# A change to a kernel

A Trainium2 kernel in Tile. Each change is traced through the code before it is run; then its result is given, and at the end why.

## The inputs

From the reference program:

~~~python
D_MODEL = 2048
BATCH = 1
SEQ = 512
DEPTH = 1
D_MIX = D_MODEL
GLA_HEADS = 4
GLA_DK = 64
GLA_DV = 128
GLA_GATE_RANK = 16
GLA_GATE_NORMALIZER = 16.0
HGRN_HEADS = 4
HGRN_DK = 128
HGRN_DV = 128
MLA_HEADS = 8
MLA_Q_RANK = 512
MLA_KV_RANK = 512
MLA_NOPE = 128
MLA_ROPE = 64
MLA_DV = 128
ROPE_THETA = 10000.0
D_FF = -(-8 * D_MODEL // (3 * 256)) * 256
CHUNK = 64
Q_BLOCK = 128
EPS = 1e-6
IN_SIZES = (
    GLA_HEADS * GLA_DK,
    GLA_HEADS * GLA_DK,
    GLA_HEADS * GLA_DV,
    GLA_GATE_RANK,
    GLA_HEADS * GLA_DV,
    HGRN_HEADS * HGRN_DK,
    HGRN_HEADS * HGRN_DK,
    HGRN_HEADS * HGRN_DV,
    HGRN_HEADS * HGRN_DV,
    MLA_Q_RANK,
    MLA_KV_RANK,
    MLA_ROPE,
)
D_IN = sum(IN_SIZES)
kernel_name = "hybrid_gla_hgrn2_mla_sandwich_trunk"
_first_inputs = setup_inputs
_narrow_inputs = setup_inputs
~~~

The reference program's inputs, by name, type and shape:

~~~text
x: float32 [1, 512, 2048]
positions: int32 [1, 512]
attn_pre_norm: float32 [1, 2048]
w_in: float32 [1, 2048, 4688]
gla_gate_w2: float32 [1, 16, 256]
gla_gate_b: float32 [1, 256]
gla_out_norm: float32 [1, 128]
hgrn_lb_logits: float32 [1, 512]
hgrn_out_norm: float32 [1, 128]
mla_q_norm: float32 [1, 512]
mla_wq_b: float32 [1, 512, 1536]
mla_kv_norm: float32 [1, 512]
mla_wkv_b: float32 [1, 512, 2048]
mla_out_norm: float32 [1, 1024]
w_out: float32 [1, 2048, 2048]
attn_post_norm: float32 [1, 2048]
ffn_pre_norm: float32 [1, 2048]
w_gate: float32 [1, 2048, 5632]
w_up: float32 [1, 2048, 5632]
w_down: float32 [1, 5632, 2048]
ffn_post_norm: float32 [1, 2048]
~~~

## The kernel

This version passes the check below. Parts that the changes do not touch are left out, as marked.

~~~python
from contextlib import ExitStack
import numpy as np
import concourse.bass as bass
import concourse.tile as tile
from concourse import mybir
F32 = mybir.dt.float32
F32R = mybir.dt.float32r
I32 = mybir.dt.int32
U8 = mybir.dt.uint8
AF = mybir.ActivationFunctionType
ALU = mybir.AluOpType
PSUM = bass.MemoryType.PSUM
P = 128
S = 512
D = 2048
KT = D // P
DFF = 5632
FT = DFF // P
EPS = 1e-6
NTT = S // P
NU = 62
NMIX = 15
NEXT = 22
NR = 3
NHU = 30
NEA = 8
NPRE = 26
NUNIT = FT
NLAST = 6
NPOOL = 16
NWARM = 8
LEVELS = (64, 32, 16, 8, 4, 2, 1)
O_GQ, O_GK, O_GV, O_GLOW, O_GOUT = 0, 256, 512, 1024, 1040
O_HQ, O_HF, O_HI, O_HOUT = 1552, 2064, 2576, 3088
O_QC, O_KVC, O_KPE = 3600, 4112, 4624
C_PRE, C_POST, C_FFN = 0, 16, 32
C_MQ, C_MKV, C_MO = 48, 52, 56
C_GO, C_HO, C_LB, C_GB = 64, 65, 66, 70
C_INVF, C_SGN = 72, 73
NCC = 74
TWO_PI = 2.0 * np.pi
M23 = float(1.5 * 2 ** 23)
M34 = float(1.5 * 2 ** 34)
def _bits12(v):
    m, e = np.frexp(v)
    return float(np.ldexp(np.floor(m * 4096.0), e - 12))
CW1 = _bits12(TWO_PI)
CW2 = _bits12(TWO_PI - CW1)
CW3 = float(np.float32(TWO_PI - CW1 - CW2))
class Net:
    def __init__(self, tc, t, out):
        self.tc = tc
        self.nc = tc.nc
        self.t = t
        self.out = out
        self.uid = 0
    def nm(self, s):
        self.uid += 1
        return f"{s}{self.uid}"
    def u(self, dt=F32):
        return self.U.tile([P, 512], dt, tag="u", name=self.nm("u"))
    def mx(self, dt=F32):
        return self.M.tile([P, 512], dt, tag="m", name=self.nm("m"))
    def sm(self, n=4, dt=F32):
        return self.C.tile([P, 8], dt, tag="small", name=self.nm("sm"), bufs=20)[:, :n]
    def acc(self):
        return self.PA.tile([P, 512], F32, tag="acc", name=self.nm("acc"))
    def aux(self):
        return self.PX.tile([P, 512], F32, tag="aux", name=self.nm("aux"))
    def hp(self, off=40000):
        return self.tc.high_priority(off)
    def wload(self, src, n=1024):
        st = self.R.tile([P, 1024], F32, tag="ws", name=self.nm("ws"), bufs=NR)[:, :n]
        self.nc.sync.dma_start(st, src)
        return st
    def whi(self, st, n=1024):
        h = self.R.tile([P, 1024], F32R, tag="wh", name=self.nm("wh"), bufs=NR)[:, :n]
        self.nc.scalar.activation(h, st, AF.Copy)
        return h
    def wlo(self, st, h, n=1024, pool=0):
        nc = self.nc
        lo = self.R.tile([P, 1024], F32R, tag="wl", name=self.nm("wl"), bufs=NR)[:, :n]
        d = n - pool
        nc.vector.tensor_tensor(lo[:, :d], st[:, :d], h[:, :d], op=ALU.subtract)
        if pool:
            nc.gpsimd.tensor_tensor(lo[:, d:], st[:, d:], h[:, d:], op=ALU.subtract)
        return lo
    def wsplit(self, src, n=1024):
        with self.hp():
            st = self.wload(src, n)
            h = self.whi(st, n)
            return h, self.wlo(st, h, n)
    def mm3(self, ps, ah, al, bh, bl, start, stop):
        mm = self.nc.tensor.matmul
        mm(ps, lhsT=ah, rhs=bh, start=start, stop=False)
        mm(ps, lhsT=ah, rhs=bl, start=False, stop=False)
        mm(ps, lhsT=al, rhs=bh, start=False, stop=stop)
    def split(self, src, hi=None, lo=None, alloc=None):
        alloc = alloc or self.u
        hi = alloc(F32R) if hi is None else hi
        lo = alloc(F32R) if lo is None else lo
        self.nc.scalar.activation(hi, src, AF.Copy)
        self.nc.vector.tensor_tensor(lo, src, hi, op=ALU.subtract)
        return hi, lo
    def gemm_fm(self, w, blk, xs, evac, ps=None):
        nk = len(xs)
        ps = ps or [self.acc(), self.acc()]
        for kc in range(nk // 4):
            wh, wl = self.wsplit(w[blk, kc])
            for k4 in range(4):
                k = kc * 4 + k4
                xh, xl = xs[k]
                for c in range(2):
                    sl = slice(k4 * 256 + c * P, k4 * 256 + (c + 1) * P)
                    self.mm3(ps[c], wh[:, sl], wl[:, sl], xh, xl, k == 0, k == nk - 1)
        with self.hp():
            for c in range(2):
                evac(c, ps[c])
    def gemm_tm(self, w, blk, xs, evac):
        nk = len(xs)
        ps = [self.acc() for _ in range(NTT)]
        for kc in range(nk // 2):
            wh, wl = self.wsplit(w[blk, kc])
            for k2 in range(2):
                k = kc * 2 + k2
                xh, xl = xs[k]
                ws = slice(k2 * 512, (k2 + 1) * 512)
                for tt in range(NTT):
                    ts = slice(tt * P, (tt + 1) * P)
                    self.mm3(ps[tt], xh[:, ts], xl[:, ts], wh[:, ws], wl[:, ws],
                             k == 0, k == nk - 1)
        with self.hp():
            for tt in range(NTT):
                evac(tt, ps[tt])
    def rstd(self, ss, n, cols, eng=None):
# ... lines 136 to 146 left out
        for _ in range(3):
            eng.tensor_tensor(w, y, y, op=ALU.mult)
            eng.tensor_tensor(w, w, v, op=ALU.mult)
            if eng is nc.vector:
                eng.scalar_tensor_tensor(y, w, 1.5, y, op0=ALU.add, op1=ALU.mult)
            else:
                eng.tensor_scalar(w, w, 1.5, None, op0=ALU.add)
                eng.tensor_tensor(y, y, w, op=ALU.mult)
        return y
    def colsum(self, sqs, ps=None):
        ps = self.aux()[:, :NTT] if ps is None else ps
        for tt in range(NTT):
            for i, sq in enumerate(sqs):
                self.nc.tensor.matmul(ps[:, tt:tt + 1], lhsT=sq[:, tt * P:(tt + 1) * P],
                                      rhs=self.one, start=i == 0, stop=i == len(sqs) - 1)
        return ps
    def bcast(self, r):
        ps = self.aux()
        for tt in range(NTT):
            self.nc.tensor.matmul(ps[:, tt * P:(tt + 1) * P],
                                  lhsT=r[:, tt:tt + 1].broadcast_to([P, P]),
                                  rhs=self.ident, start=True, stop=True)
        return ps
    def colrms(self, sqs, n):
        return self.rstd(self.colsum(sqs), n, NTT)
    def run(self, ctx):
        tc, nc, t = self.tc, self.nc, self.t
        E = ctx.enter_context
        self.C = E(tc.tile_pool(name="cst", bufs=1))
        self.R = E(tc.tile_pool(name="ring", bufs=1))
        self.U = E(tc.tile_pool(name="uni", bufs=NU))
        self.PA = E(tc.tile_pool(name="pacc", bufs=4, space=PSUM))
        self.PX = E(tc.tile_pool(name="paux", bufs=4, space=PSUM))
        nc.scalar.preload_act_table_set("natural_log_exp_and_others")
        self.consts()
        with tc.tile_pool(name="mix", bufs=NMIX) as self.M:
            c = lambda shape, dt, name: self.M.tile(shape, dt, name=name, bufs=1)
# ... lines 184 to 190 left out
        with tc.tile_pool(name="ec", bufs=1, reuse_waits="tile") as self.EC:
            self.wout()
        with tc.tile_pool(name="ext", bufs=NEXT, reuse_waits="tile") as self.M:
            self.down()
    def consts(self):
        nc, t = self.nc, self.t
        c = lambda shape, dt, name: self.C.tile(shape, dt, name=name)
        self.col = c([P, NCC], F32, "col")
        with self.hp():
            nc.sync.dma_start(self.col, t["cols"])
        self.ident = c([P, P], F32, "ident")
        self.one = c([P, 1], F32, "one")
        nc.gpsimd.memset(self.one, 1.0)
        self.lmask = c([P, 7 * 64], U8, "lmask")
    def g(self, i):
        return self.col[:, i:i + 1]
    def load_xk(self, k):
        nc, t = self.nc, self.t
        with self.hp():
            st = self.mx()
            nc.sync.dma_start(st, t["xT"][k])
            xh, xl = self.u(F32R), self.u(F32R)
            nc.scalar.activation(xh, st, AF.Copy, scale=self.g(C_PRE + k))
            nc.vector.scalar_tensor_tensor(xl, st, self.g(C_PRE + k), xh,
                                           op0=ALU.mult, op1=ALU.subtract)
            self.x.append((xh, xl))
        if k == 0:
            self.xss = st
            nc.scalar.activation(st, st, AF.Square)
        else:
            nc.scalar.activation(st, st, AF.Square)
            (nc.vector if k % 2 else nc.gpsimd).tensor_tensor(self.xss, self.xss, st, op=ALU.add)
    def wfirst(self, src):
        nc = self.nc
        r = [self.R.tile([P, 1024], dt, tag=tag, name=self.nm(tag), bufs=NR)
             for dt, tag in ((F32, "ws"), (F32R, "wh"), (F32R, "wl"))]
        for k in range(4):
            st, h, lo = (v[:, k * 256:(k + 1) * 256] for v in r)
            if k == 0:
                self.load_xk(0)
            with self.hp():
                nc.sync.dma_start(st, src[:, k * 256:(k + 1) * 256])
                nc.scalar.activation(h, st, AF.Copy)
                nc.vector.tensor_tensor(lo, st, h, op=ALU.subtract)
            if k:
                self.load_xk(k)
        return r[1], r[2]
    def first_blocks(self, w, evac):
# ... lines 239 to 243 left out
        for i in range(NWARM):
            nc.tensor.matmul(wp, lhsT=wz[:, :P], rhs=wz, start=True, stop=True)
        ps = [[self.acc(), self.acc()] for _ in range(2)]
        for kc in range(KT // 4):
            for b in range(2):
                if kc == 0 and b == 0:
                    wh, wl = self.wfirst(w[b, kc])
                else:
                    wh, wl = self.wsplit(w[b, kc])
                if b == 1 and kc < 3:
                    for k in range(kc * 4 + 4, kc * 4 + 8):
                        self.load_xk(k)
                for k4 in range(4):
                    k = kc * 4 + k4
                    xh, xl = self.x[k]
                    for c in range(2):
                        sl = slice(k4 * 256 + c * P, k4 * 256 + (c + 1) * P)
                        self.mm3(ps[b][c], wh[:, sl], wl[:, sl], xh, xl, k == 0, k == KT - 1)
        nc.sync.dma_start(self.ident, t["ident"])
        self.rx = self.C.tile([P, NTT], F32, name="rx")
# ... lines 264 to 275 left out
    def mixer(self):
        nc, t = self.nc, self.t
        wf, wt = t["wf"], t["wt"]
        def scaled(dst, fn=None, mul=None):
            def ev(c, ps):
                o = self.u()
                dst.append(o)
                if mul is None:
                    nc.vector.tensor_tensor(o, ps, self.rbx, op=ALU.mult)
                else:
                    nc.vector.scalar_tensor_tensor(o, ps, mul, self.rbx,
                                                   op0=ALU.mult, op1=ALU.mult)
                if fn is not None:
                    nc.scalar.activation(o, o, fn)
            return ev
        def tokmaj(dst, fn=AF.Copy):
            def ev(tt, ps):
                o = self.u()
                dst.append(o)
                nc.scalar.activation(o, ps, fn, scale=self.rx[:, tt:tt + 1])
            return ev
        hf, hq, hi, gk, gq, gv, qc, kvc = ([] for _ in range(8))
# ... lines 298 to 304 left out
        def hgrn(h):
            k, b = self.hgrn_prep(h, hf[h])
            yield
            yield from self.gla_group(hq[h], k, b, 1.0, [(hi, h, 0, P, 4 + h)], done)
        def gla(p):
            b = self.gla_prep(p, kpe)
            yield
            yield from self.gla_group(gq[p], gk[p], b, 1.0 / 16.0,
                                      [(gv, 2 * p, 0, 64, 2 * p),
                                       (gv, 2 * p + 1, 64, 128, 2 * p + 1)], done)
        def weave(*gens):
            gens = list(gens)
            while gens:
                for g in list(gens):
                    if next(g, 0) == 0:
                        gens.remove(g)
# ... lines 321 to 346 left out
        qn = [self.split(x) for x in qc]
        def finish():
            for idx, o, r in done:
                sg = gates[2 + idx // 4]
                hs = slice(idx % 4 * P, (idx % 4 + 1) * P)
                for c in range(NTT):
                    cs = slice(c * P, (c + 1) * P)
                    nc.vector.scalar_tensor_tensor(o[:, cs], o[:, cs], r[:, c:c + 1],
                                                   sg[c][:, hs], op0=ALU.mult, op1=ALU.mult)
                y[idx] = o
# ... lines 357 to 363 left out
    def prep_lb(self):
        nc = self.nc
        lg = self.col[:, C_LB:C_LB + 4]
        c = lambda n: self.C.tile([P, 4], F32, name=n)
# ... lines 368 to 379 left out
    def softlog(self, src, bias=0.0):
        nc = self.nc
        l = self.mx()
        nc.scalar.activation(l, src, AF.Abs, bias=bias)
        nc.scalar.activation(l, l, AF.Exp, scale=-1.0)
        nc.scalar.activation(l, l, AF.Ln, bias=1.0)
        return l
    def scan(self, lg):
        b = self.mx()
        self.nc.vector.tensor_tensor_scan(b, self.rmask, lg, 0.0, op0=ALU.mult, op1=ALU.add)
        return b
    def hgrn_prep(self, h, x):
        nc = self.nc
        l = self.softlog(x)
        nc.vector.scalar_tensor_tensor(x, x, 0.0, l, op0=ALU.min, op1=ALU.subtract)
        nc.vector.tensor_scalar(x, x, self.lbc[:, h:h + 1], None, op0=ALU.add)
        l2 = self.softlog(x, self.lbn[:, h:h + 1])
        nc.vector.scalar_tensor_tensor(l, x, self.lba[:, h:h + 1], l2, op0=ALU.max, op1=ALU.add)
        b = self.scan(l)
        nc.scalar.activation(x, l, AF.Exp)
        nc.vector.tensor_scalar(x, x, -1.0, 1.0, op0=ALU.mult, op1=ALU.add)
        return x, b
    def low80(self):
        nc, t = self.nc, self.t
        ps = self.acc()
        for kc in range(2):
            wh, wl = self.wsplit(t["w80"][kc], 640)
            for k8 in range(8):
                k = kc * 8 + k8
                sl = slice(k8 * 80, (k8 + 1) * 80)
                self.mm3(ps[:80, :], wh[:, sl], wl[:, sl], *self.x[k], k == 0, k == KT - 1)
        o = self.u()
        with self.hp():
            nc.vector.tensor_tensor(o[:80], ps[:80], self.rbx[:80], op=ALU.mult)
        return o
    def gla_prep(self, p, low):
        nc = self.nc
        ps = self.aux()
        nc.tensor.matmul(ps, lhsT=self.w2[64:80, p * P:(p + 1) * P], rhs=low[64:80, :],
                         start=True, stop=True)
        z = self.mx()
        nc.scalar.activation(z, ps, AF.Identity, bias=self.g(C_GB + p))
        l = self.softlog(z)
        nc.vector.scalar_tensor_tensor(z, z, 0.0, l, op0=ALU.min, op1=ALU.subtract)
        return self.scan(z)
    def gla_group(self, q, k, b, esc, heads, done):
# ... lines 426 to 428 left out
        A = []
        for (_, _, p0, p1, _) in heads:
# ... lines 431 to 442 left out
        for li, s in enumerate(LEVELS):
# ... lines 444 to 448 left out
            dv = v3(d)
            nc.vector.tensor_tensor(dv[:, :, 1, :], bv[:, :, 1, :], ref, op=ALU.subtract)
            if s > 1:
                nc.vector.tensor_tensor(dv[:, :, 0, :], ref, bv[:, :, 0, :], op=ALU.subtract)
                nc.scalar.activation(d, d, AF.Exp, scale=esc)
                kt = kts[li % 2]
            else:
                nc.scalar.activation(dv[:, :, 1, :], dv[:, :, 1, :], AF.Exp, scale=esc)
                kt = k
            if li < 2:
                nc.gpsimd.tensor_tensor(kt, k, d, op=ALU.mult)
            elif s > 1:
                nc.gpsimd.tensor_tensor(v3(kt)[:, :, 0, :], v3(k)[:, :, 0, :], dv[:, :, 0, :],
                                        op=ALU.mult)
            m = P - s
# ... lines 464 to 478 left out
            else:
                qt = self.M.tile([P, 256], F32, tag="qt", name=self.nm("qt"), bufs=4)
# ... lines 481 to 490 left out
            for hi in range(nh):
                av = A[hi][:m].rearrange("p (c n t s) -> p c n t s", c=NTT, t=2, s=s)[:, :, :, 1, :]
                nc.vector.copy_predicated(av, mk, pv[hi])
            yield
        n3 = 3 * P
        e = self.mx()
# ... lines 497 to 499 left out
        nc.vector.tensor_tensor(d.rearrange("p (c i) -> p c i", c=NTT)[:, :3, :],
                                bv[:, :3, P - 1:P].broadcast_to([P, 3, P]), bv[:, :3, :],
                                op=ALU.subtract)
        nc.scalar.activation(d[:, :n3], d[:, :n3], AF.Exp, scale=esc)
        nc.gpsimd.tensor_tensor(d[:, :n3], d[:, :n3], k[:, :n3], op=ALU.mult)
        yield
        eb = self.sm(4)
        nc.vector.tensor_copy(eb, e.rearrange("p (c i) -> p c i", c=NTT)[:, :, P - 1])
        nc.gpsimd.tensor_tensor(e[:, P:], e[:, P:], q[:, P:], op=ALU.mult)
        ps = self.aux()
        for c in range(3):
            nc.tensor.transpose(ps[:, c * P:(c + 1) * P], d[:, c * P:(c + 1) * P], self.ident)
        kt = self.mx()
        nc.scalar.copy(kt[:, :n3], ps[:, :n3])
        ps = self.aux()
        for c in range(3):
# ... lines 516 to 520 left out
        for c in range(1, 3):
            nc.vector.scalar_tensor_tensor(st[:, c * P:(c + 1) * P], st[:, (c - 1) * P:c * P],
                                           eb[:, c:c + 1], ps[:, c * P:(c + 1) * P],
                                           op0=ALU.mult, op1=ALU.add)
        yield
        res = []
        ss = self.sm(NTT * nh)
        for hi, (v, vh, p0, p1, idx) in enumerate(heads):
# ... lines 529 to 536 left out
            o = (q, k)[hi]
            nc.scalar.copy(o, ps)
            sq = self.mx()
            nc.scalar.activation(sq, o, AF.Square)
# ... lines 541 to 547 left out
    def rope_tables(self):
# ... lines 549 to 551 left out
        V = nc.vector
# ... lines 553 to 555 left out
        V.tensor_scalar(n, r, float(np.float32(1.0 / TWO_PI)), M23, op0=ALU.mult, op1=ALU.add)
        V.tensor_scalar(n, n, M23, None, op0=ALU.subtract)
        V.tensor_scalar(nh, n, M34, None, op0=ALU.add)
        V.tensor_scalar(nh, nh, M34, None, op0=ALU.subtract)
        nl = self.mx()
        V.tensor_tensor(nl, n, nh, op=ALU.subtract)
        for a, cw in ((nh, CW1), (nl, CW1), (nh, CW2), (nl, CW2), (n, CW3)):
            V.scalar_tensor_tensor(r, a, -cw, r, op0=ALU.mult, op1=ALU.add)
        V.tensor_scalar(r, r, 3.1415925, -3.1415925, op0=ALU.min, op1=ALU.max)
        self.cosT, self.sinT = self.u(), self.u()
        nc.scalar.activation(self.sinT, r, AF.Sin, scale=self.g(C_SGN))
        nc.scalar.activation(r, r, AF.Sin, scale=0.5)
        nc.scalar.activation(r, r, AF.Square)
        V.tensor_scalar(self.cosT, r, -2.0, 1.0, op0=ALU.mult, op1=ALU.add)
    def rope(self, x, p1, y):
        nc = self.nc
        xs = self.mx()
        for b in range(0, p1, 64):
            nc.scalar.copy(xs[b:b + 32], x[b + 32:b + 64])
            nc.scalar.copy(xs[b + 32:b + 64], x[b:b + 32])
        nc.gpsimd.tensor_tensor(xs[:p1], xs[:p1], self.sinT[:p1], op=ALU.mult)
        nc.vector.tensor_tensor(y[:p1], x[:p1], self.cosT[:p1], op=ALU.mult)
        nc.vector.tensor_tensor(y[:p1], y[:p1], xs[:p1], op=ALU.add)
    def rope_k(self, low):
        nc = self.nc
        y = self.mx()
        self.rope(low, 64, y)
        nc.scalar.copy(y[64:128], y[0:64])
        self.split(y, self.kph, self.kpl)
    def lat_norm(self, xs, c0):
        nc = self.nc
        sqs = []
        for x in xs:
            sq = self.mx()
            nc.scalar.activation(sq, x, AF.Square)
            sqs.append(sq)
        for i in (0, 2):
            nc.vector.tensor_tensor(sqs[i], sqs[i], sqs[i + 1], op=ALU.add)
        nc.vector.tensor_tensor(sqs[0], sqs[0], sqs[2], op=ALU.add)
        ps = self.bcast(self.colrms(sqs[:1], 512))
        for i, x in enumerate(xs):
            nc.vector.scalar_tensor_tensor(x, x, self.g(c0 + i), ps, op0=ALU.mult, op1=ALU.mult)
    def mla(self, qn, kvn, y):
        nc, t = self.nc, self.t
        mm = nc.tensor.matmul
        scale = (128 + 64) ** -0.5
        ssum = self.u()
        hd = {}
        vs, ropes = {}, {}
        def prep(h):
            if h % 4 == 0:
                vs[h // 4] = v = []
                def ev_v(tt, ps):
                    o = self.u()
                    nc.scalar.copy(o, ps)
                    v.append(o)
                self.gemm_tm(t["wkvv"], h // 4, kvn, ev_v)
            if h % 2 == 0:
                ps = self.acc()
                wh, wl = self.wsplit(t["wqr"][h // 2], 512)
                for k in range(4):
                    sl = slice(k * P, (k + 1) * P)
                    self.mm3(ps, wh[:, sl], wl[:, sl], *qn[k], k == 0, k == 3)
                with self.hp():
                    x = self.mx()
                    nc.scalar.copy(x, ps)
                    yy = self.mx()
                    self.rope(x, P, yy)
                    ropes[h], ropes[h + 1] = ra, rb = self.u(F32R), self.u(F32R)
                    nc.scalar.activation(ra[:64], yy[:64], AF.Copy)
                    nc.scalar.activation(rb[64:], yy[64:], AF.Copy)
                    nc.vector.tensor_tensor(yy[:64], yy[:64], ra[:64], op=ALU.subtract)
                    nc.vector.tensor_tensor(yy[64:], yy[64:], rb[64:], op=ALU.subtract)
                    nc.scalar.activation(ra[64:], yy[:64], AF.Copy)
                    nc.scalar.activation(rb[:64], yy[64:], AF.Copy)
            ps = [self.acc(), self.acc()]
            wh, wl = self.wsplit(t["wqk"][h, 0])
            for k in range(4):
                for c in range(2):
                    sl = slice(k * 256 + c * P, k * 256 + (c + 1) * P)
                    self.mm3(ps[c], wh[:, sl], wl[:, sl], *(qn, kvn)[c][k], k == 0, k == 3)
            with self.hp():
                hd[h] = self.split(ps[0]) + self.split(ps[1])
        def scores(h, tt):
            qh, ql, kh, kl = hd[h]
            rr = ropes[h]
            rs = slice(64 * (h % 2), 64 * (h % 2) + 64)
            ts = slice(tt * P, (tt + 1) * P)
            nk = (tt + 1) * P
            n = max(256, nk)
            ps = self.aux()
            pn = ps[:, :n]
            mm(pn, lhsT=qh[:, ts], rhs=kh[:, :n], start=True, stop=False)
            mm(pn, lhsT=qh[:, ts], rhs=kl[:, :n], start=False, stop=False)
            mm(pn, lhsT=ql[:, ts], rhs=kh[:, :n], start=False, stop=False)
            mm(pn, lhsT=rr[:, ts], rhs=self.kph[:, :n], start=False, stop=False)
            mm(pn, lhsT=rr[rs, ts], rhs=self.kpl[rs, :n], start=False, stop=True)
            s = self.mx()
            m = self.sm(1)
            nc.vector.tensor_tensor_reduce(
                out=s[:, :nk], in0=ps[:, :nk], in1=self.causal[:, 384 - tt * P:512],
                op0=ALU.add, op1=ALU.max, scale=1.0, scalar=-3e38, accum_out=m)
            nb, l = self.sm(1), self.sm(1)
            nc.vector.tensor_scalar(nb, m, -scale, None, op0=ALU.mult)
            nc.scalar.activation(s[:, :nk], s[:, :nk], AF.Exp, bias=nb, scale=scale,
                                 accum_out=l)
            rl1 = self.sm(1)
            nc.vector.reciprocal(rl1, l)
            nc.vector.tensor_scalar(s[:, :nk], s[:, :nk], rl1, None, op0=ALU.mult)
            return s
        def transp(s, nk):
            pt = self.aux()
            for c in range(0, nk, P):
                nc.tensor.transpose(pt[:, c:c + P], s[:, c:c + P], self.ident)
            pT = self.mx()
            nc.scalar.copy(pT[:, :nk], pt[:, :nk])
            return pT
        po = None
        def pv(h, tt, pT):
            nonlocal po
            ts = slice(tt * P, (tt + 1) * P)
            if tt == 0:
                po = self.aux()
            v = vs[h // 4]
            for kt in range(tt + 1):
                mm(po[:, ts], lhsT=v[kt][:, (h % 4) * P:(h % 4 + 1) * P],
                   rhs=pT[:, kt * P:(kt + 1) * P], start=kt == 0, stop=kt == tt)
            if tt < NTT - 1:
                return
            gain = self.g(C_MO + h)
            hi, lo = self.u(F32R), self.u(F32R)
            nc.scalar.activation(hi, po, AF.Copy, scale=gain)
            nc.vector.scalar_tensor_tensor(lo, po, gain, hi, op0=ALU.mult, op1=ALU.subtract)
            y[8 + h] = (hi, lo)
            if h == 0:
                nc.scalar.activation(ssum, po, AF.Square)
            else:
                sq = self.mx()
                nc.scalar.activation(sq, po, AF.Square)
                nc.gpsimd.tensor_tensor(ssum, ssum, sq, op=ALU.add)
        prep(0)
        self.finish()
        prep(1)
        su, pu = {}, {}
        NUN = 8 * NTT
        for i in range(NUN + 3):
            if i < NUN:
                su[i] = scores(i // NTT, i % NTT)
            if i % NTT == 1 and i // NTT + 2 < 8:
                prep(i // NTT + 2)
            if i == 26:
                self.wout_pre(y)
            j = i - 2
            if 0 <= j < NUN:
                pu[j] = transp(su.pop(j), (j % NTT + 1) * P)
            j = i - 3
            if j >= 0:
                pv(j // NTT, j % NTT, pu.pop(j))
        self.ssum = ssum
    def wout_chunk(self, y, b, kc, ps, ts=slice(0, S)):
        wh, wl = self.wsplit(self.t["wo"][b, kc])
        for k4 in range(4):
            k = kc * 4 + k4
            yh, yl = y[k]
            for c in range(2):
                sl = slice(k4 * 256 + c * P, k4 * 256 + (c + 1) * P)
                self.mm3(ps[c][:, ts], wh[:, sl], wl[:, sl], yh[:, ts], yl[:, ts],
                         k % 8 == 0, k % 8 == 7)
    def wout_pre(self, y):
        nc = self.nc
        for i in range(8):
            ps = self.aux()
            for c in range(NTT):
                cs = slice(c * P, (c + 1) * P)
                nc.tensor.transpose(ps[:, cs], y[i][:, cs], self.ident)
            gain = self.g(C_GO if i < 4 else C_HO)
            hi, lo = self.u(F32R), self.u(F32R)
            nc.scalar.activation(hi, ps, AF.Copy, scale=gain)
            nc.vector.scalar_tensor_tensor(lo, ps, gain, hi, op0=ALU.mult, op1=ALU.subtract)
            y[i] = (hi, lo)
        self.wps = {}
        for b in range(2):
            self.wps[b] = [self.acc(), self.acc()]
            for kc in range(2):
                self.wout_chunk(y, b, kc, self.wps[b])
    def wout(self):
        tc, nc = self.tc, self.nc
        p2 = self.wps2
        self.ms = []
        with ExitStack() as ea:
            self.M = ea.enter_context(tc.tile_pool(name="ea", bufs=NEA, reuse_waits="tile"))
            with self.hp():
                for b in range(2):
                    for c in range(2):
                        m, q = self.u(), self.mx()
                        nc.scalar.copy(m, self.wps[b][c])
                        nc.vector.tensor_copy(q, p2[b][c])
                        self.ms.append(m)
                        p2[b][c] = q
            with tc.manual_schedule(engines={mybir.EngineType.PE, mybir.EngineType.DVE,
                                             mybir.EngineType.Activation, mybir.EngineType.Pool}):
                self.bridge(p2, ea)
    def ev(self):
        return self.EC.tile([P, 256], F32, tag="ev", name=self.nm("ev"), bufs=5)
    def gv(self):
        return self.EC.tile([P, 512], F32, tag="g", name=self.nm("g"), bufs=4)
    def bridge(self, q01, ea):
        tc, nc, t, y = self.tc, self.nc, self.t, self.y
        H = (slice(0, 256), slice(256, 512))
        tt_ = nc.vector.tensor_tensor
        x2d, hd, pcd = t["x2d"], t["hd"], t["pcd"]
        ss = self.C.tile([P, 16], F32, name="ss2")
        mss = self.mx()
        ps, rs, sqs = {}, {}, {}
        pre_, post, cur = {}, {}, [0]
        hq = lambda: self.M.tile([P, 256], F32, tag="hq", name=self.nm("hq"), bufs=12)
        rm = [self.EC.tile([P, 256], F32, name=f"rm{i}") for i in range(2)]
        r2 = [self.EC.tile([P, 256], F32, name=f"r2{i}") for i in range(2)]
        def at(d, i, f, *args):
            d.setdefault(i, []).append((f, args))
        def ocolsum():
            rs["o"] = self.colsum([self.ssum])
        def orstd():
            rs["o"] = self.rstd(rs["o"], 1024, NTT)
        def obcast():
            rs["o"] = self.bcast(rs["o"])
        def ocopy():
            self.rbm = self.u()
            nc.scalar.copy(self.rbm, rs["o"])
        def ofix(k):
            m, q = self.ms[k], q01[k // 2][k % 2]
            nc.gpsimd.tensor_tensor(q, q, self.rbm, op=ALU.mult)
            nc.gpsimd.tensor_tensor(m, m, q, op=ALU.add)
            sq = mss if k == 0 else q
            nc.scalar.activation(sq, m, AF.Square)
            if k:
                nc.gpsimd.tensor_tensor(mss, mss, sq, op=ALU.add)
        def wout_mm(b, kc, hf):
            def f(wh, wl):
                if kc % 2 == 0:
                    al = self.aux if kc else self.acc
                    ps[b, hf, kc // 2] = al()[:, :256], al()[:, :256]
                p = ps[b, hf, kc // 2]
                for k4 in range(4):
                    k = kc * 4 + k4
                    yh, yl = y[k]
                    for c in range(2):
                        sl = slice(k4 * 256 + c * P, k4 * 256 + (c + 1) * P)
                        self.mm3(p[c], wh[:, sl], wl[:, sl], yh[:, H[hf]], yl[:, H[hf]],
                                 k % 8 == 0, k % 8 == 7)
            return f
        def evac(b, hf):
# ... lines 808 to 815 left out
            for c in range(2):
                sq = hq()
                nc.scalar.activation(sq, self.ms[2 * b + c][:, H[hf]], AF.Square)
                if b < 7:
                    nc.gpsimd.tensor_tensor(mss[:, H[hf]], mss[:, H[hf]], sq, op=ALU.add)
                sqs[b, hf].append(sq)
        def colsum(hf):
            p = self.aux()
            for i in range(2):
                tt = 2 * hf + i
                ws = [mss[:, tt * P:(tt + 1) * P]]
                ws += [q[:, i * P:(i + 1) * P] for q in sqs[7, hf]]
                for j, wq in enumerate(ws):
                    nc.tensor.matmul(p[:, i:i + 1], lhsT=wq, rhs=self.one,
                                     start=j == 0, stop=j == len(ws) - 1)
            rs[hf] = p[:, :2]
        def rstd(hf):
            rs[hf] = self.rstd(rs[hf], D, 2)
        def bcast(hf):
            p = self.aux()
            for i in range(2):
                nc.tensor.matmul(p[:, i * P:(i + 1) * P],
                                 lhsT=rs[hf][:, i:i + 1].broadcast_to([P, P]),
                                 rhs=self.ident, start=True, stop=True)
            rs[hf] = p[:, :256]
        def rcopy(dst, hf):
            nc.scalar.copy(dst[hf], rs[hf])
        xr = {}
        def xload(hf, k):
            xr[k] = hq()
            nc.sync.dma_start(xr[k], t["xT"][k][:, H[hf]])
        def xk(hf, k):
            m, x = self.ms[k][:, H[hf]], xr.pop(k)
            nc.vector.scalar_tensor_tensor(m, m, self.g(C_POST + k), rm[hf],
                                           op0=ALU.mult, op1=ALU.mult)
            nc.gpsimd.tensor_tensor(m, x, m, op=ALU.add)
        trp = {}
        def tr(kq, tt):
            p = trp[kq, tt] = self.aux()
            for k4 in range(4):
                nc.tensor.transpose(p[:, k4 * P:(k4 + 1) * P],
                                    self.ms[kq * 4 + k4][:, tt * P:(tt + 1) * P], self.ident)
        def trout(kq, tt):
            p = trp.pop((kq, tt))
            o, q = self.mx(), self.mx()
            nc.scalar.copy(o, p)
            nc.sync.dma_start(x2d[tt, kq], o)
            nc.scalar.activation(q, o, AF.Square, accum_out=ss[:, 4 * tt + kq:4 * tt + kq + 1])
        def rstd2(hf):
            r = self.sm(2)
            nc.vector.reduce_sum(r, ss[:, 8 * hf:8 * hf + 8].rearrange("p (t k) -> p t k", t=2),
                                 axis=mybir.AxisListType.X)
            rs[hf] = self.rstd(r, D, 2)
        A = {n: [None] * 8 for n in ("A11", "A12", "A22", "S1", "S2", "S3", "S4")}
        def asplit(n, k, x):
            a = A[n][k] = self.u(F32R)
            nc.scalar.activation(a[:, :256], x, AF.Copy)
            at(pre_, cur[0] + 1, tt_, a[:, 256:], x, a[:, :256], ALU.subtract)
        def uk(hf, k):
            m = self.ms[k][:, H[hf]]
            nc.vector.scalar_tensor_tensor(m, m, self.g(C_FFN + k), r2[hf],
                                           op0=ALU.mult, op1=ALU.mult)
            if hf == 0:
                asplit(("A11", "A12")[k // 8], k % 8, m)
        sv = {}
        def spair(k, part):
            a11, a21 = (self.ms[k][:, h] for h in H)
            a12, a22 = (self.ms[k + 8][:, h] for h in H)
            if part == 0:
                s1, s2, s3 = hq(), hq(), hq()
                tt_(s3, a11, a21, op=ALU.subtract)
                tt_(s1, a21, a22, op=ALU.add)
                asplit("S3", k, s3)
                tt_(s2, s1, a11, op=ALU.subtract)
                asplit("S1", k, s1)
                sv[k] = s2
            else:
                s4, s2 = hq(), sv.pop(k)
                tt_(s4, a12, s2, op=ALU.subtract)
                asplit("S2", k, s2)
                asplit("S4", k, s4)
# ... lines 897 to 900 left out
        def tmp():
            return self.EB.tile([P, 1024], F32, tag="wt", name=self.nm("wt"), bufs=4)
        def tdiff(u, o, a, b):
            d = un[u]
            d[o] = tmp()
            tt_(d[o], d[a], d[b], op=ALU.subtract)
        def early(u, n):
            if n < 3:
                un[u][SRC[n]] = self.wload(wgu[u, n - 1])
            elif n == 6:
                tdiff(u, "t2", "22", "t1")
            elif n == 7:
                tdiff(u, "t3", "22", "12")
            elif n == 3:
                tdiff(u, "t4", "t2", "21")
        def raws(u):
            d = un[u]
            if u < NPRE:
                d["11"] = self.wload(wgu[u, 0])
            for q in (2, 3):
                st = self.EB.tile([P, 1024], F32, tag="wsx", name=self.nm("wsx"), bufs=3)
                nc.sync.dma_start(st, wgu[u, q])
                d["12" if q == 2 else "22"] = st
            if u < NPRE:
                d["21"] = self.wload(wgu[u, 1])
                d["p1"], d["g"] = self.ev(), self.gv()
                nc.sync.dma_start(d["p1"], pcd[u, 0])
                nc.sync.dma_start(d["g"][:, :256], pcd[u, 1])
        SRC = {1: "11", 2: "21", 6: "t2", 7: "t3", 5: "t1", 3: "22", 4: "t4"}
        KIND = {1: "A11", 2: "A12", 3: "S4", 4: "A22", 5: "S1", 6: "S2", 7: "S3"}
        def prod(u, n, pre):
            def f(wh, wl):
                cnt[0] += 1
                p = (self.acc if pre or cnt[0] % 2 else self.aux)()[:, :256]
                for k in range(8):
                    a, c = A[KIND[n]][k], slice(k * P, (k + 1) * P)
                    self.mm3(p, wh[:, c], wl[:, c], a[:, :256], a[:, 256:], k == 0, k == 7)
                un[u][n] = p
            return f
        def pevac(u, n, pre):
            d = un[u]
            p = d.pop(n)
            if n == 1:
                d["p1"] = self.ev()
                nc.scalar.copy(d["p1"], p)
                if pre:
                    nc.sync.dma_start(pcd[u, 0], d["p1"])
            elif n == 2:
                if pre:
                    tt_(d["p1"], p, d["p1"], op=ALU.add)
                    nc.sync.dma_start(pcd[u, 1], d["p1"])
                else:
                    d["g"] = self.gv()
                    tt_(d["g"][:, :256], p, d["p1"], op=ALU.add)
            elif n == 6:
                d["u2"] = self.ev()
                tt_(d["u2"], p, d["p1"], op=ALU.add)
            elif n == 7:
                d["u3"] = self.ev()
                tt_(d["u3"], p, d["u2"], op=ALU.add)
            elif n == 5:
                d["v"] = self.gv()
                tt_(d["v"][:, :256], p, d["u2"], op=ALU.add)
                tt_(d["v"][:, 256:], p, d["u3"], op=ALU.add)
            elif n == 3:
                tt_(d["v"][:, :256], p, d["v"][:, :256], op=ALU.add)
            else:
                tt_(d["g"][:, 256:], d["u3"], p, op=ALU.subtract)
                nc.scalar.activation(d["g"], d["g"], AF.Silu)
        def hout(u):
            d = un[u]
            tt_(d["v"], d["v"], d["g"], op=ALU.mult)
            nc.sync.dma_start(hd[u], d["v"])
            un[u] = None
        items = [(lambda b=b, kc=kc: self.wload(t["wo"][b, kc]), wout_mm(b, kc, hf), 256)
                 for hf in range(2) for b in range(2, 8) for kc in range(4)]
        NB = 24
        at(post, 0, ocolsum)
        at(pre_, 2, orstd)
        at(post, 3, obcast)
        at(pre_, 5, ocopy)
        for k in range(4):
            at(pre_, 5 + 2 * k, ofix, k)
        for hf in range(2):
            o = hf * NB
            for b in range(2, 8):
                at(pre_, o + 4 * (b - 2) + 5, evac, b, hf)
            z = o + NB
            at(post, z + 1, colsum, hf)
            at(pre_, z + 3, rstd, hf)
            at(post, z + 4, bcast, hf)
            at(pre_, z + 6, rcopy, rm, hf)
            for k in range(KT):
                at(pre_, z + 4 + k // 2, xload, hf, k)
                at(pre_, z + 6 + k // 2, xk, hf, k)
            for kq in range(4):
                for tt in range(2):
                    at(post, z + 9 + 2 * kq, tr, kq, 2 * hf + tt)
                    at(pre_, z + 10 + 2 * kq, trout, kq, 2 * hf + tt)
            at(pre_, z + 17, rstd2, hf)
            at(post, z + 18, bcast, hf)
            at(pre_, z + 20, rcopy, r2, hf)
            if hf == 0:
                for k in range(KT):
                    at(pre_, z + 20 + k // 2, uk, hf, k)
            else:
                for k in range(8):
                    at(pre_, z + 20 + 3 * k, uk, hf, k)
                    at(pre_, z + 20 + 3 * k, uk, hf, k + 8)
                    at(pre_, z + 21 + 3 * k, spair, k, 0)
                    at(pre_, z + 22 + 3 * k, spair, k, 1)
        for u0 in range(0, NPRE, 4):
            for n in (1, 2):
                for u in range(u0, min(u0 + 4, NPRE)):
                    i = len(items)
                    items.append((lambda u=u, n=n: self.wload(wgu[u, n - 1]), prod(u, n, True), 256))
                    at(pre_, i + 1, pevac, u, n, True)
        npre = len(items)
        tops = {}
        for u in (*range(NPRE, NUNIT), *range(NPRE)):
            for n in ((6, 7, 5, 3, 4) if u < NPRE else (1, 2, 6, 7, 5, 3, 4)):
                i = len(items)
                if n == 6:
                    at(tops, i - 2, raws, u)
                    at(tops, i - 1, tdiff, u, "t1", "12", "11")
                at(tops, i, early, u, n)
                items.append((lambda u=u, n=n: un[u][SRC[n]], prod(u, n, False), 0))
                at(pre_, i + 1, pevac, u, n, False)
            at(pre_, i + 2, hout, u)
        srcs, his, los = [], [], []
        nt = 0
        for i in range(len(items) + 2):
            cur[0] = i
            n = min(i + 3, len(items))
            while len(srcs) < n:
                srcs.append(items[len(srcs)][0]())
            while len(his) < n:
                his.append(self.whi(srcs[len(his)]))
            for f, args in sorted(pre_.get(i, ()), key=lambda v: v[0] is not rcopy):
                f(*args)
            if i + 5 == npre:
                nt = npre - 2
                ea.close()
                self.EB = ea.enter_context(tc.tile_pool(name="eb", bufs=1, reuse_waits="tile"))
            while nt and nt <= i + 3:
                for f, args in tops.get(nt, ()):
                    f(*args)
                nt += 1
            while len(los) < n:
                j = len(los)
                los.append(self.wlo(srcs[j], his[j], 1024, items[j][2] if j > NPOOL else 0))
            if i < len(items):
                items[i][1](his[i], los[i])
                his[i] = los[i] = srcs[i] = None
            for f, args in post.get(i, ()):
                f(*args)
    def down(self):
        nc, t = self.nc, self.t
        hs = []
        def load(k):
            h = self.u() if k < NHU else self.mx()
            nc.sync.dma_start(h, t["hd"][k])
            hs.append(h)
        for k in range(4):
            load(k)
        gr, x2 = [], {}
        def loads():
            for i in range(4):
                gr.append(self.u())
                nc.scalar.dma_start(gr[i], t["grow"][:, i * 512:(i + 1) * 512].broadcast_to([P, 512]))
            for tt in range(NTT):
                for c in range(4):
                    x2[tt, c] = self.u()
                    nc.scalar.dma_start(x2[tt, c], t["x2d"][tt, c])
        fg, ssc = {}, {}
        def evac(p, tt, ps):
            if p == 0:
                ssc[tt] = self.C.tile([P, 4], F32, name=f"ssc{tt}")
            for c in range(2):
                cc = p * 2 + c
                f = self.u()
                nc.scalar.activation(f, ps[c], AF.Square, accum_out=ssc[tt][:, cc:cc + 1])
                nc.vector.tensor_tensor(f, ps[c], gr[cc], op=ALU.mult)
                fg[tt, cc] = f
        for p in range(2):
            ps = {tt: (self.acc(), self.aux()) for tt in range(NTT)}
            nlast = NLAST if p else 0
            for k in range(FT - nlast):
                wh, wl = self.wsplit(t["wd"][p, k])
                if p == 0 and k + 4 < FT:
                    load(k + 4)
                with self.hp():
                    hh, hl = self.split(hs[k], alloc=self.mx if p or k > 16 else self.u)
                if p == 0 and k == 24:
                    loads()
                for tt in range(NTT):
                    ts = slice(tt * P, (tt + 1) * P)
                    for c in range(2):
                        cs = slice(c * 512, (c + 1) * 512)
                        self.mm3(ps[tt][c], hh[:, ts], hl[:, ts], wh[:, cs], wl[:, cs],
                                 k == 0, k == FT - 1)
            if not p:
# ... lines 1103 to 1106 left out
            for k in range(FT - nlast, FT):
                with self.hp():
                    st = self.wload(t["wd"][p, k])
                    last.append((self.split(hs[k], alloc=self.mx), [self.split(st[:, :512]),
                                                     self.split(st[:, 512:])]))
            for tt in range(NTT):
                ts = slice(tt * P, (tt + 1) * P)
                for i, ((hh, hl), w) in enumerate(last):
                    for c in range(2):
                        self.mm3(ps[tt][c], hh[:, ts], hl[:, ts], *w[c], False, i == nlast - 1)
                evac(p, tt, ps[tt])
                ss = self.sm(1)
# ... lines 1119 to 1125 left out
def _fm(w, cols=None):
    if cols is not None:
        w = w[:, cols]
    k, n = w.shape
    return np.ascontiguousarray(
        w.reshape(k // 512, 4, P, n // 256, 256).transpose(3, 0, 2, 1, 4)
    ).reshape(n // 256, k // 512, P, 1024)
def _tm(w, cols):
    w = w[:, cols]
    k, n = w.shape
    return np.ascontiguousarray(
        w.reshape(k // 256, 2, P, n // 512, 512).transpose(3, 0, 2, 1, 4)
    ).reshape(n // 512, k // 256, P, 1024)
def _r(a, n):
    return np.arange(a, a + n)
def _layout(i):
# ... lines 1142 to 1172 left out
    T = lambda n: f[n][0].reshape(-1, P).T
    invf = np.float32(10000.0) ** (-np.arange(0, 64, 2, dtype=np.float32) / np.float32(64.0))
    sgn = np.where(np.arange(P) % 64 < 32, -1.0, 1.0).astype(np.float32)
    a["cols"] = np.ascontiguousarray(np.concatenate([
        T("attn_pre_norm"), T("attn_post_norm"), T("ffn_pre_norm"), T("mla_q_norm"),
        T("mla_kv_norm"), T("mla_out_norm"), T("gla_out_norm"), T("hgrn_out_norm"),
        T("hgrn_lb_logits"), T("gla_gate_b"), np.tile(invf, 4)[:, None], sgn[:, None]], axis=1))
# ... lines 1180 to 1188 left out
def kernel(**inputs):
# ... lines 1190 to 1193 left out
    t = {n: nc.dram_tensor(n + "_in", v.shape, mybir.dt.from_np(v.dtype),
                           kind="ExternalInput").ap() for n, v in arrays.items()}
    for n, shape in (("x2d", (4, 4, P, 512)), ("hd", (FT, P, 512)), ("pcd", (NPRE, 2, P, 256))):
        t[n] = nc.dram_tensor(n, shape, F32, kind="Internal").ap()
    out = nc.dram_tensor("out_y", (S, D), F32, kind="ExternalOutput").ap()
    with tile.TileContext(nc, schedule_with_timeline_sim=True) as tc, ExitStack() as ctx:
        Net(tc, t, out).run(ctx)
    r = run_bass_kernel_spmd(nc, [{n + "_in": v for n, v in arrays.items()}], core_ids=[0])
    return r.results[0]["out_y"].reshape(1, S, D)
~~~

## The check

Each version is built for the chip and then run in the instruction-level simulator with its race detector on. The run must end, and the outputs must be finite and agree with the reference within bounds. A version can fail by a data race, a semaphore race, a deadlock, NaN or inf, wrong values, a read of memory that it has not written, or a refusal by the build. The simulator fills memory that was never written with NaN and refuses most reads of bytes that still belong to an earlier tile. Tile gives a tile its slot at its first write; tiles of one tag take their slots in the order in which the code first writes them, while other ready work may be reordered; a deadlock over slots is found when the kernel is built.

## Change 1, to the kernel above

~~~diff
--- before.py
+++ after.py
@@ -24,7 +24,7 @@
 NR = 3
 NHU = 30
 NEA = 8
-NPRE = 26
+NPRE = 24
 NUNIT = FT
 NLAST = 6
 NPOOL = 16
@@ -611,31 +611,39 @@
                     v.append(o)
                 self.gemm_tm(t["wkvv"], h // 4, kvn, ev_v)
             if h % 2 == 0:
-                ps = self.acc()
+                pr = self.acc()
                 wh, wl = self.wsplit(t["wqr"][h // 2], 512)
                 for k in range(4):
                     sl = slice(k * P, (k + 1) * P)
-                    self.mm3(ps, wh[:, sl], wl[:, sl], *qn[k], k == 0, k == 3)
-                with self.hp():
-                    x = self.mx()
-                    nc.scalar.copy(x, ps)
-                    yy = self.mx()
-                    self.rope(x, P, yy)
-                    ropes[h], ropes[h + 1] = ra, rb = self.u(F32R), self.u(F32R)
-                    nc.scalar.activation(ra[:64], yy[:64], AF.Copy)
-                    nc.scalar.activation(rb[64:], yy[64:], AF.Copy)
-                    nc.vector.tensor_tensor(yy[:64], yy[:64], ra[:64], op=ALU.subtract)
-                    nc.vector.tensor_tensor(yy[64:], yy[64:], rb[64:], op=ALU.subtract)
-                    nc.scalar.activation(ra[64:], yy[:64], AF.Copy)
-                    nc.scalar.activation(rb[:64], yy[64:], AF.Copy)
+                    self.mm3(pr, wh[:, sl], wl[:, sl], *qn[k], k == 0, k == 3)
             ps = [self.acc(), self.acc()]
             wh, wl = self.wsplit(t["wqk"][h, 0])
             for k in range(4):
                 for c in range(2):
                     sl = slice(k * 256 + c * P, k * 256 + (c + 1) * P)
                     self.mm3(ps[c], wh[:, sl], wl[:, sl], *(qn, kvn)[c][k], k == 0, k == 3)
-            with self.hp():
-                hd[h] = self.split(ps[0]) + self.split(ps[1])
+            yield
+            hd[h] = self.split(ps[0]) + self.split(ps[1])
+            if h % 2:
+                return
+            yield
+            yy = self.mx()
+            xs = self.mx()
+            for b in range(0, P, 64):
+                nc.scalar.copy(xs[b:b + 32], pr[b + 32:b + 64])
+                nc.scalar.copy(xs[b + 32:b + 64], pr[b:b + 32])
+            nc.vector.tensor_tensor(yy, pr, self.cosT, op=ALU.mult)
+            nc.gpsimd.tensor_tensor(xs, xs, self.sinT, op=ALU.mult)
+            yield
+            nc.vector.tensor_tensor(yy, yy, xs, op=ALU.add)
+            ropes[h], ropes[h + 1] = ra, rb = self.u(F32R), self.u(F32R)
+            nc.scalar.activation(ra[:64], yy[:64], AF.Copy)
+            nc.scalar.activation(rb[64:], yy[64:], AF.Copy)
+            nc.vector.tensor_tensor(yy[:64], yy[:64], ra[:64], op=ALU.subtract)
+            nc.vector.tensor_tensor(yy[64:], yy[64:], rb[64:], op=ALU.subtract)
+            yield
+            nc.scalar.activation(ra[64:], yy[:64], AF.Copy)
+            nc.scalar.activation(rb[:64], yy[64:], AF.Copy)
         def scores(h, tt):
             qh, ql, kh, kl = hd[h]
             rr = ropes[h]
@@ -693,16 +701,22 @@
                 sq = self.mx()
                 nc.scalar.activation(sq, po, AF.Square)
                 nc.gpsimd.tensor_tensor(ssum, ssum, sq, op=ALU.add)
-        prep(0)
+        for _ in prep(0):
+            pass
         self.finish()
-        prep(1)
+        for _ in prep(1):
+            pass
+        stage = iter(())
         su, pu = {}, {}
         NUN = 8 * NTT
         for i in range(NUN + 3):
             if i < NUN:
                 su[i] = scores(i // NTT, i % NTT)
             if i % NTT == 1 and i // NTT + 2 < 8:
-                prep(i // NTT + 2)
+                stage = prep(i // NTT + 2)
+                next(stage)
+            else:
+                next(stage, 0)
             if i == 26:
                 self.wout_pre(y)
             j = i - 2
@@ -998,11 +1012,11 @@
                     at(post, z + 9 + 2 * kq, tr, kq, 2 * hf + tt)
                     at(pre_, z + 10 + 2 * kq, trout, kq, 2 * hf + tt)
             at(pre_, z + 17, rstd2, hf)
-            at(post, z + 18, bcast, hf)
-            at(pre_, z + 20, rcopy, r2, hf)
+            at(post, z + 17 + hf, bcast, hf)
+            at(pre_, z + 19 + hf, rcopy, r2, hf)
             if hf == 0:
                 for k in range(KT):
-                    at(pre_, z + 20 + k // 2, uk, hf, k)
+                    at(pre_, z + 19 + k // 2, uk, hf, k)
             else:
                 for k in range(8):
                     at(pre_, z + 20 + 3 * k, uk, hf, k)
~~~

### Trace

1. Hunks in order.
 a. `NPRE = 26` → `24`: item count, shape of `pcd`, trip at which `ea` closes.
 b. `prep(h)` becomes a generator. The rope PSUM tile is renamed `pr`, `yy`/`xs` (tag m) replace `x`/`yy`/`rope`, `hp()` is dropped, and the work is cut by `yield`s. Tags touched: acc, m, u.
 c. Driver: `for _ in prep(0): pass`, the same for 1, then `stage = prep(...)`, `next(stage)` or `next(stage, 0)`.
 d. Bridge: for hf 0, `bcast` moves to z+17, `rcopy` to z+19, `uk` to z+19+k//2. For hf 1 they stay at z+18, z+20, z+20+3k.

2. Hunk a, counts. `items` starts with 2·6·4 = 48 wout entries. The pre loop steps `u0` by 4 through 0..20 and adds 48, so npre = 96 (100 before). `pcd` follows `NPRE` in its shape, and `raws` and the later loops test `u < NPRE`, so indices agree. The late list starts with u = 24; its n = 6 item is index 98, so `raws(24)` sits at tops 96.

3. Hunk a, closing of `ea`. `if i + 5 == npre` now fires at i = 91 (95 before). For hf = 1, z = 48, so `at(pre_, z + 22 + 3 * k, spair, k, 1)` with k = 7 gives i = 91. Question: is anything from that pool read later? `spair(7, 1)` takes `s4` from `hq()` (pool `ea`) and calls `asplit("S2", ...)` and `asplit("S4", ...)`, and `asplit` books `at(pre_, cur[0] + 1, tt_, a[:, 256:], x, a[:, :256], ...)` at 92. So `s2` and `s4` are read at i = 92, one trip after `ea.close()`. Before, there were three trips of slack. The first write of `eb` is issued at i = 93 (`nt <= i + 3` reaches 96). Whether a read after the close is refused, raced or still covered by the release is not something the Trainium skill says. It stays an open fault, not the basis of the verdict.

4. Hunk b, legality and PSUM. `nc.vector.tensor_tensor(yy, pr, self.cosT, ...)` has one PSUM input, which VectorE may take (the Trainium skill's PSUM page allows at most one). `nc.scalar.copy(xs[b:b + 32], pr[b + 32:b + 64])` reads PSUM on ScalarE. GpSimd touches only `xs` and `sinT`, both SBUF. `xs` is written for b = 0 and 64, four blocks of 32, so all 128 partitions are written before the multiply. acc use for an even head is `pr` plus two in `ps`, three of 4; `ps` is read in the second segment and `pr` in the third. These parts hold.

5. Segments of an even `prep(h)`, counted by its `yield`s:
 - seg 1: matmuls into `pr`, `ps`; yield 1.
 - seg 2: `hd[h] = self.split(ps[0]) + self.split(ps[1])`; `if h % 2: return`; yield 2.
 - seg 3: `yy`, `xs`, copies, two multiplies; yield 3.
 - seg 4: add; `ropes[h], ropes[h + 1] = ra, rb`; `ra[:64]`, `rb[64:]`; subtractions; yield 4.
 - seg 5: `nc.scalar.activation(ra[64:], yy[:64], AF.Copy)` and `nc.scalar.activation(rb[:64], yy[64:], AF.Copy)`.
 Five segments need five `next` calls. An odd head has two.

6. Driver, first trips. `prep(0)` and `prep(1)` are drained by `for`, so heads 0 and 1 are complete: `ropes[0]` and `ropes[1]` have all 128 partitions.
 - i = 0: `stage` is the empty iterator; nothing.
 - i = 1: 1 % 4 == 1 and 0 + 2 < 8, so `stage = prep(2)`; seg 1.
 - i = 2: `next(stage, 0)`; seg 2.
 - i = 3: seg 3.
 - i = 4: seg 4, stopping at yield 4.
 - i = 5: 5 % 4 == 1 and 1 + 2 = 3 < 8, so `stage = prep(3)` replaces the suspended generator.
 Question: does anything resume the old one? `stage` is its only reference in the printed driver, and it is overwritten. Segment 5 of `prep(2)` never executes.

7. Middle and last trips. `prep(4)` gets its calls at i = 9, 10, 11, 12 and is dropped at 13. `prep(6)` gets 17, 18, 19, 20 and is dropped at 21. Odd heads 3, 5, 7 start at 5, 13, 21 and need only two calls, so their `hd` is complete; `hd[7]` is set at i = 22, before scores at 28. Only the even preps from 2 onward lose their last segment.

8. Consequence. `ropes[2]` is a fresh `self.u(F32R)` tile in which only partitions 0–63 were written, and `ropes[3]` has only 64–127. At i = 8, `scores(2, 0)` runs `mm(pn, lhsT=rr[:, ts], rhs=self.kph[:, :n], ...)`. `rr[:, ts]` spans all 128 partitions, so rows 64–127 of `ra` are read although no instruction writes them in this tile. The slot holds either never-written bytes or an earlier u tile's data. Could another line write them? The remaining accesses to `ropes` are reads in `scores`. The fault is met on every schedule.

9. Slots of tag m. `yy` and `xs` span trips 3 to 4 and are released by their last accessors, with 15 slots in the pool. No cycle is visible here.

10. Hunk d. For hf 0, z = 24: `rstd2` runs in pre_ 41, `bcast` in post 41 (post follows pre), `rcopy` in pre_ 43, sorted first by `v[0] is not rcopy`, and `uk` starts at 43. The last `trout` is at 40 and the last `tr` at 39, so `ms` is free to be rescaled. aux at 41: evac of hf 1 runs in pre_ 41, before the new tile; at 42 two more are taken, three in all. u at 47: 16 `ms`, 32 `y`, 8 A11, 2 A12, perhaps `rbm`: 59 at most from these, within 62. A11 low halves are done by 47, before item 48; A12's by 51, before item 52. It closes.

11. Weighing. The missing fifth `next` leaves half of `ra` and `rb` unwritten for heads 2 to 7, and the matmul reads that half at trip 8, independent of schedule. The early `ea.close()` is a second fault met later in the program, with an effect that depends on the builder. The forecast is a refused read of unwritten or stale bytes in the MLA scores.

Verdict before the run: it reads memory that it has not written, or goes out of bounds (chance of passing: 3 in 100).

### Result

The version read memory that it had not written, or went out of bounds.

~~~text
RuntimeError: Attempt to read data for sbuf tensor u742_4206 (id: 627) accessed memory that's potentially conflicting with
  - u65_371 (line 61, 
~~~

## Trying a fix

Steps 5 to 8: likely `u742_4206` is an even head's `ra` or `rb`, its unwritten half holding bytes of `u65_371` (line 61; message cut there). The repair must finish within four calls. Step 3's tiles, read at 92 after `ea.close()` at 91, need a later close.

~~~diff
--- before.py
+++ after.py
@@ -642,5 +642,4 @@
             nc.vector.tensor_tensor(yy[:64], yy[:64], ra[:64], op=ALU.subtract)
             nc.vector.tensor_tensor(yy[64:], yy[64:], rb[64:], op=ALU.subtract)
-            yield
             nc.scalar.activation(ra[64:], yy[:64], AF.Copy)
             nc.scalar.activation(rb[:64], yy[64:], AF.Copy)
@@ -1053,5 +1052,5 @@
             for f, args in sorted(pre_.get(i, ()), key=lambda v: v[0] is not rcopy):
                 f(*args)
-            if i + 5 == npre:
+            if i + 4 == npre:
                 nt = npre - 2
                 ea.close()
~~~

Without its last `yield`, an even `prep` ends on its fourth call: `prep(2)` at trip 4, before `scores(2, 0)` at 8. Closing `ea` at 92 puts the deferred subtractions first, and `raws(24)` still writes `eb` at 93. Live tiles fit: three accumulators for an even head and about 57 tiles of tag u near trip 21. The remaining risk is a slot order or bridge fault hidden so far, which seems moderate to small. Chance of passing: 85 in 100.

The patched version passed the check.

The run confirms that emitting the last two copies within the fourth call cures the fault; the patched version was not run on a chip. "need a later close" is not proven. "three accumulators for an even head" omits the four that `gemm_tm` takes first in `prep(4)`. The copies give up their own trip, and `ea` closes one trip later. Draining `stage` before its reassignment was another place.

## Why change 1 failed

The check's description gives the rule: the simulator refuses most reads of bytes that still belong to an earlier tile. The unwritten half of a new tile's slot can still hold such bytes. Before the change `prep` was a plain function that ran to its end, so both halves of each rope tile were written before `scores` of that head. A chip would be harmed (not run): the copies are absent from the program, and the matmul would multiply leftover bytes into the scores.

The trace in hindsight. The forecast was right. Steps 5 and 6 decided it, and step 8 carried it to the matmul. The message settles step 8's choice in favour of an earlier tile's bytes. Step 11 goes further than step 3: it calls the early `ea.close()` a second fault, where step 3 leaves an open one, and no run shows a failure from it. The patched version moves the close to i = 92, after the reads of `s2` and `s4`, so its pass does not answer step 3's question, for the simulator or for the chip. Step 3 rested on unknown builder behaviour, with `spair` partly left out, and step 10 leaned on the left-out lines of `evac`. Step 4's "three of 4" is false for head 4, where `gemm_tm` first takes all four accumulators.

To carry over. When a helper is turned into a generator stepped once per trip, count its segments (`yield`s plus one) against the `next` calls made before its results are read or its reference is overwritten, and list the writes in any segment left over.
